# A change to a kernel

A Trainium2 kernel in raw Bass. Each change is traced through the code before it is run; then its result is given, and at the end why.

## The inputs

From the reference program:

~~~python
D_MODEL = 1024
BATCH = 1
SEQ = 512
DEPTH = 1
DEC_BATCH = 8
DEC_SEQ = 4
PAST_LEN = 2048
PAGE_SIZE = 128
EPS = 1e-6
N_MEM = 256
POOL_WINDOWS = (2, 4, 8, 16)
POOL_GROUP = 128
POOL_WIDTH = POOL_GROUP * len(POOL_WINDOWS)
POOL_HIST = max(POOL_WINDOWS) - 1
MLA_HEADS = 8
Q_LORA = 384
KV_LORA = 256
QK_NOPE = 64
QK_ROPE = 32
V_HEAD = 64
ROPE_BASE = 10000.0
ATTN_BLOCK = 128
X_HEADS = 4
X_HEAD_DIM = 128
X_WIDTH = X_HEADS * X_HEAD_DIM
N_BRANCH = 3
SPLITS = (POOL_WIDTH, Q_LORA, KV_LORA, QK_ROPE, X_WIDTH)
IN_WIDTH = sum(SPLITS) + N_BRANCH * D_MODEL
PEER_HEADS = 8
N_KEYS = 128
N_EXPERTS = N_KEYS * N_KEYS
PEER_QDIM = 256
PEER_HALF = PEER_QDIM // 2
PEER_TOPK = 16
PEER_CHUNK = 128
kernel_name = 'pool_mla_memory_peer_hybrid_step'
~~~

The reference program's inputs, by name, type and shape:

~~~text
x_prompt: float32 [1, 512, 1024]
x_sample: float32 [8, 4, 1024]
cache_kv_latent: float32 [1, 160, 128, 256]
cache_k_rope: float32 [1, 160, 128, 32]
state_pool: float32 [1, 8, 15, 512]
cache_mem_k: float32 [1, 8, 256, 4, 128]
cache_mem_v: float32 [1, 8, 256, 4, 128]
page_table: int32 [8, 16]
mem_prompt: float32 [1, 256, 1024]
attn_norm: float32 [1, 1024]
w_in: float32 [1, 1024, 4768]
q_norm: float32 [1, 384]
kv_norm: float32 [1, 256]
w_q_up: float32 [1, 384, 8, 96]
w_uk: float32 [1, 256, 8, 64]
w_uv: float32 [1, 256, 8, 64]
w_pool_grp: float32 [1, 4, 128, 128]
pool_scale: float32 [1, 512]
mem_norm: float32 [1, 1024]
w_mem_k: float32 [1, 1024, 4, 128]
w_mem_v: float32 [1, 1024, 4, 128]
w_pool_out: float32 [1, 512, 1024]
w_mla_out: float32 [1, 512, 1024]
w_x_out: float32 [1, 512, 1024]
w_o: float32 [1, 1024, 1024]
ffn_norm: float32 [1, 1024]
w_peer_q: float32 [1, 1024, 8, 256]
peer_k1: float32 [1, 128, 128]
peer_k2: float32 [1, 128, 128]
peer_u: float32 [1, 16384, 1024]
peer_v: float32 [1, 16384, 1024]
final_norm: float32 [1024]
~~~

## The kernel

This version passes the check below. Parts that the changes do not touch are left out, as marked.

~~~python
from contextlib import ExitStack
from itertools import chain as joined
import concourse.bass as bass
from concourse import mybir
from concourse.bass import DynSlice, IndirectOffsetOnAxis
ALU = mybir.AluOpType
ACT = mybir.ActivationFunctionType
F32 = mybir.dt.float32
U32 = mybir.dt.uint32
AX_X = mybir.AxisListType.X
P = 128
D = 1024
DK = D // P
EPS = 1e-6
NS = 32
NB = 8
TS = 4
SEQ = 512
NT = NS + SEQ
# ... lines 20 to 25 left out
H = 8
NOPE, ROPE, VD = 64, 32, 64
QD = NOPE + ROPE
QL, KL = 384, 256
XH, XD = 4, 128
PAGES, PAGE = 16, 128
PGRP = 2
LATW = KL + ROPE
OFF_U, OFF_CQ, OFF_CKV, OFF_KR, OFF_QX, OFF_G = 0, 512, 896, 1152, 1184, 1696
EH, NKEY, TOPK = 8, 128, 16
RING = 12
QUADS = P // 4
QJ = 2 * EH
# ... lines 39 to 48 left out
STREAM = [("qkv", 0, 256), ("qkv", 256, 256), ("qkv", 512, 160),
          ("u", 0, 256), ("u", 256, 256), ("qx", 0, 256), ("qx", 256, 256),
          ("mk", 0, 256), ("mk", 256, 256), ("mv", 0, 256), ("mv", 256, 256)]
WRING = 4
# ... lines 53 to 57 left out
        elif what in ("u", "qx"):
# ... lines 59 to 74 left out
    return out + [("v", TILES - 1, n) for n in range(NS)]
ORDER = gather_order()
# ... lines 77 to 104 stand in the diff
    def advance(self, tick):
        while self.done < len(TICKS) and TICKS[self.done] <= tick:
            next(self.units)
            self.done += 1
# ... lines 109 to 116 left out
    for n, (kind, q, h, _) in enumerate(ATT):
# ... lines 118 to 123 left out
def hybrid_step(nc, x_prompt, x_sample, cache_lat, cache_kr, state_pool, cache_mk, cache_mv, page_table,
# ... lines 125 to 128 left out
    with ExitStack() as ctx:
        sem = lambda name: ctx.enter_context(nc.semaphore(name))
        ARENA = 207 * 1024
        arena = ctx.enter_context(nc.sbuf_tensor("arena", [P, ARENA // 4], F32))
        bank = ctx.enter_context(nc.psum_tensor("bank", [P, 8, 512], F32))
        def at(kb, shape, dt=F32):
            n = 1
            for s in shape:
                n *= s
            a = int(kb * 256)
            assert a == kb * 256 and a + n <= ARENA // 4, (kb, shape)
            v = arena[:, a:a + n]
            if dt != F32:
                v = v.bitcast(dt)
            if len(shape) > 1:
                names = "abcd"[:len(shape)]
                v = v.rearrange(f"p ({' '.join(names)}) -> p {' '.join(names)}",
                                **{n: s for n, s in zip(names, shape)})
            return v
# ... lines 148 to 160 left out
        pagetab = at(4.25, [P], mybir.dt.int32)
# ... lines 162 to 169 left out
        xnT = at(20, [DK, NT])
        pyT = at(37, [4, NT])
        moT = at(45.5, [4, NT])
        xoT = at(54, [4, NT])
        qxT = at(62.5, [4, NT])
        qT = at(71, [H, NT])
        cT = at(88, [2, NT])
        krT = at(92.25, [NT])
        cqkv = at(94.5, [TILES, 672])
# ... lines 179 to 191 left out
        qnT = at(164.75, [3, NT])
        qtm = at(147.75, [2, 768])
        dT = at(155.75, [PG, NT])
        wpool = at(171.5, [PG, P])
        psum_a = at(164.75, [SEQ + HIST])
        psum_b = at(167, [SEQ + HIST])
        ssum_a = at(169.25, [NB, HIST + TS])
# ... lines 199 to 221 stand in the diff
        rmax, nm, alpha, psm = (at(104.65625 + 0.0625 * i, [STEPS]) for i in range(4))
        rnew, nmn, psn, lsum, lrec = (at(104.90625 + 0.0078125 * i, [2]) for i in range(5))
# ... lines 224 to 229 left out
        kT = at(115.75, [H, SEQ])
        vtm = at(131.75, [4, 512])
        mkT = at(139.75, [XH, MEM])
# ... lines 233 to 241 stand in the diff
        hall_a, hall_b = at(62.5, [2, D]), at(37, [3, D])
        hall = [hall_a[:, 0], hall_a[:, 1], hall_b[:, 0], hall_b[:, 1], hall_b[:, 2]]
        hn_a, hn_b = at(70.5, [2, D]), at(57, [D])
        hn = [hn_a[:, 0], hn_a[:, 1], hn_b, hn_a[:, 0], hn_a[:, 1]]
        hnT = xnT
        sc_a, sc_b = at(78.5, [2, QJ, NKEY]), at(49, [QJ, NKEY])
# ... lines 248 to 279 left out
        ld_const, ld_gain, ld_w, ld_state = sem("ld_const"), sem("ld_gain"), sem("ld_w"), sem("ld_state")
        zeroed = sem("zeroed")
        ld_x = [sem(f"ld_x{i}") for i in range(3)]
        sqrt_done, xs_done, xT_mm, xT_ev = map(sem, ("sqrt_done", "xs_done", "xT_mm", "xT_ev"))
        ld_ring = [sem(f"ld_ring{i}") for i in range(WRING)]
        st_mm, st_ev = sem("st_mm"), sem("st_ev")
        rstd_read, q_sqrt, q_norm_done, kr_done, c_mm, c_ev_d, c_ev_a = map(
            sem, ("rstd_read", "q_sqrt", "q_norm_done", "kr_done", "c_mm", "c_ev_d", "c_ev_a"))
        qu_mm, qu_ev, qu_rope, qt_mm, qt_ev = map(sem, ("qu_mm", "qu_ev", "qu_rope", "qt_mm", "qt_ev"))
        hi_mm, hi_ev, uo_mm, uo_ev, pool_d, pool_mm, pool_ev = map(
# ... lines 290 to 301 stand in the diff
            sem, ("mt_mm", "mt_ev", "ms_mm", "ms_max", "ms_exp", "mp_mm", "mp_ev", "mo_mm", "mo_ev",
                  "mx_mm", "mx_ev"))
        bank_zero = sem("bank_zero")
# ... lines 305 to 317 stand in the diff
         acc_free, hs_zero, ld_hs) = map(sem, (
            "tk_gap", "tk_exp", "id_next", "idt_mm", "idt_ev", "gelu_done", "w_done", "wt_mm", "z_zero", "z_done",
            "u_free", "v_free", "acc_free", "hs_zero", "ld_hs"))
        f_sqrt, f_out = sem("f_sqrt"), sem("f_out")
        h_in = sem("h_in")
        st_y = sem("st_y")
        stored, st_lat, st_pool = sem("stored"), sem("st_lat"), sem("st_pool")
        dve_chain, act_chain = sem("dve_chain"), sem("act_chain")
        block = ctx.enter_context(nc.Block())
        @block.sync
        def _(sp):
            n_store = 0
            def store(dst, src):
                nonlocal n_store
                n_store += 1
                sp.dma_start(dst, src).then_inc(stored, 16)
            def load_x(i):
                if i >= 3:
                    sp.wait_ge(xT_mm, 2 * (i - 2))
                dst = xin[:, i % 3]
                if i == 0:
                    sp.dma_start(dst[0:NS], x_sample.rearrange("b t d -> (b t) d")).then_inc(ld_x[0], 16)
# ... lines 340 to 378 left out
            sp.dma_start(pagetab[0:1], page_table.rearrange("(a b) n -> a (b n)", a=1)).then_inc(ld_gain, 16)
            sp.dma_start(hist[0:NB * HIST], state_pool[0].rearrange("b t c -> (b t) c")).then_inc(ld_state, 16)
# ... lines 381 to 391 left out
            for dst, src in ((lat_s[0].rearrange("b t c -> (b t) c"), cqkv[0:NS, 0, QL:QL + KL]),
                             (lat_p[0, 0].rearrange("(t p) c -> p t c", p=P), cqkv[:, 1:, QL:QL + KL]),
                             (kr_s[0].rearrange("b t c -> (b t) c"), krp[0:NS, 0, NOPE:QD]),
                             (kr_p[0, 0].rearrange("(t p) c -> p t c", p=P), krp[:, 1:, NOPE:QD])):
                sp.dma_start(dst, src).then_inc(st_lat, 16)
            sp.wait_ge(qu_mm, 2 * TILES)
            sp.dma_start(wpool[:], w_pool_grp[0].rearrange("g c d -> c g d")).then_inc(ld_pool, 16)
            sp.wait_ge(uo_ev, 2)
            for b in range(NB):
                sp.dma_start(pool_s[0, b, HIST - TS:HIST], uout[b * TS:(b + 1) * TS, 0]).then_inc(st_pool, 16)
# ... lines 402 to 487 stand in the diff
                    sp.wait_ge(ps_mm, STEPS)
# ... lines 489 to 504 stand in the diff
            sp.wait_ge(wo_ev, 20)
            for j in range(4):
# ... lines 507 to 515 left out
            sp.wait_ge(st_pool, 16 * (NB + 1))
# ... lines 517 to 519 left out
        def _(pool):
            pool.memset(ss[:], 1.0).then_inc(zeroed, 1)
            pool.memset(cqkv[:, 0], 0.0).then_inc(zeroed, 1)
            pool.memset(krp[:], 0.0).then_inc(zeroed, 1)
            pool.memset(uP[:, :, 0:HIST], 0.0).then_inc(zeroed, 1)
            pool.memset(eps[:], EPS).then_inc(zeroed, 1)
# ... lines 526 to 552 stand in the diff
                if s >= RING:
# ... lines 554 to 568 left out
        def _(pe):
            def turn(dst, src, n):
                return pe.transpose(dst, src, eye[0:n, 0:n])
            def sum_k(dst, lhs, rhs, n):
                for k in range(n):
                    last = pe.matmul(dst, lhs(k), rhs(k), start=(k == 0), stop=(k == n - 1))
                return last
# ... lines 576 to 709 left out
            def att_scores(u):
# ... lines 711 to 713 left out
                dst = bank[:, u % 3, 0:L]
# ... lines 715 to 718 left out
            def att_turn(u):
                L = ATT[u][3]
# ... lines 721 to 748 left out
            for u in range(len(ATT) + 5):
# ... lines 750 to 755 left out
                for g, (_, _, _, end) in enumerate(GROUPS):
                    if u - 5 == end:
# ... lines 758 to 796 stand in the diff
                            pe.matmul(bank[32 * j:32 * j + 32, 6, w:w + NS],
                                      qlat[:, c, 4 * a + j].rearrange("p h t -> p (h t)"), cnew[:, c],
# ... lines 799 to 830 stand in the diff
                for c in range(2):
                    last = turn(bank[:, 7, c * P:(c + 1) * P], olat[:, c * P:(c + 1) * P], P)
                last.then_inc(po_mm, 1)
# ... lines 834 to 851 left out
            def mem_out(b):
# ... lines 853 to 855 left out
                turn(bank[:, 7, 384:512], smo[:, b % 2], P).then_inc(mx_mm, 1)
# ... lines 857 to 865 left out
            def mem_values(b):
# ... lines 867 to 869 left out
                for m in range(2):
                    for h in range(XH):
                        last = pe.matmul(bank[32 * h:32 * h + TS, 7, 256:256 + XD], smpT[:, m, 32 * h:32 * h + TS],
                                         smem[b % 3][:, 1, m, h * XD:(h + 1) * XD], start=(m == 0), stop=(m == 1))
                last.then_inc(mo_mm, 1)
            def sample():
                pe.wait_ge(pq_ev, QJ)
                pe.wait_ge(sc_ev, QJ)
                page_turns(0)
# ... lines 879 to 899 stand in the diff
                                         wuvs[:, c, h * VD:(h + 1) * VD], start=(c == 0), stop=(c == 1))
# ... lines 901 to 903 left out
                for c in range(4):
                    last = turn(bank[:, 7, c * NS:(c + 1) * NS], osmp[0:NS, c * P:(c + 1) * P], NS)
# ... lines 906 to 922 left out
                pe.wait_ge(mx_ev, NB)
            def part(g):
                c0, w, tiles = PARTS[g]
                mine = slice(c0, c0 + w)
                if g == 1:
                    pe.wait_ge(pq_ev, QJ)
# ... lines 929 to 941 stand in the diff
                for q in range(4):
                    pe.wait_ge(ld_wo[q % 3], 16 * wo_loads(g, q))
                    for t, p in enumerate(tiles):
# ... lines 945 to 947 left out
                        sum_k(bank[0:n, 4 + r % 4, 0:256], lambda k: mgT[:, k, t * P:t * P + n],
                              lambda k: wo[:, q % 3, k], DK).then_inc(wo_mm, 1)
# ... lines 950 to 964 left out
                if g == 0:
                    pe.wait_ge(ld_keys, 32)
                    for a in range(2):
                        last = turn(bank[:, 7, a * P:(a + 1) * P], keys[:, a], P)
# ... lines 969 to 978 stand in the diff
                        pe.wait_ge(pq_ev, QJ * g + i + 1)
                        if i >= 2:
                            pe.wait_ge(sc_ev, QJ * g + i - 1)
                        if g == 0 and i == 0:
                            pe.wait_ge(key_ev, 1)
                        for t, p in enumerate(tiles):
# ... lines 985 to 989 left out
            def turn_ids(p):
# ... lines 991 to 993 left out
                turn(bank[:, 0, 0:P], idF[:, p % 2], P).then_inc(idt_mm, 1)
            def turn_weights(p):
# ... lines 996 to 998 left out
                turn(bank[:, 1, 0:P], wts[:], P).then_inc(wt_mm, 1)
# ... lines 1000 to 1028 left out
        def _(act):
# ... lines 1030 to 1035 left out
            def copy(dst, src, scale=1.0):
                return act.activation(dst, src, ACT.Copy, scale=scale)
# ... lines 1038 to 1112 left out
            for n in range(4):
                act.wait_ge(uk_mm, n + 1)
                copy(wukT[0:NOPE, 2 * n:2 * n + 2].rearrange("p a b -> p (a b)"), bank[0:NOPE, n]).then_inc(uk_ev, 1)
            act.wait_ge(ql_mm, 1)
            for c in range(2):
                src = bank[:, 4].rearrange("p (h c b t) -> p c b h t", h=H, c=2, b=NB)[:, c]
                copy(qlat[:, c], src).then_inc(ql_ev, 1)
# ... lines 1120 to 1123 left out
            def prompt_kv_out(n):
                act.wait_ge(kv_mm, n + 1)
                b = n % 4
                if n < H:
                    dst, r = kT[0:NOPE, n], NOPE
                elif n < H + 4:
                    dst, r = vtm[:, n - H], P
                else:
                    m = n - H - 4
                    dst, r = mkT[:, 2 * m:2 * m + 2].rearrange("p a b -> p (a b)"), P
# ... lines 1134 to 1140 stand in the diff
            for u in range(len(ATT) + 6):
                if u < len(ATT):
# ... lines 1143 to 1149 left out
                if 2 <= u <= len(ATT) + 1:
                    L = ATT[u - 2][3]
# ... lines 1152 to 1154 left out
                    copy(prbT[:, u % 2, 0:L // P].rearrange("p a b -> p (a b)"),
                         bank[:, 3 + u % 2, 0:L]).then_inc(at_te, 1)
                for g, (kind, q, _, end) in enumerate(GROUPS):
                    if u - 5 == end:
                        act.wait_ge(at_xm, g + 1)
                        dst = moT if kind == "mla" else xoT
                        copy(dst[:, :, cols(q + 1)], bank[:, 7].rearrange("p (c n) -> p c n", c=4)).then_inc(at_xe, 1)
            def turns_out(s):
                for u in range(5):
                    act.wait_ge(pt_mm, 5 * s + u + 1)
                    if s >= 1:
# ... lines 1166 to 1174 stand in the diff
                    if n >= 1:
                        act.wait_ge(ms_mm, n)
                    copy(smT[:, 2 * i:2 * i + 2].rearrange("p a b -> p (a b)"), bank[:, 4 + i]).then_inc(mt_ev, 1)
            def sample():
                act.wait_ge(id_next, 2)
# ... lines 1180 to 1200 stand in the diff
                        if g == HALVES - 1:
                            act.activation(probn[:, a], bank[:, 6, w:w + NS], ACT.Exp, scale=MLA_SCALE,
                                           bias=nm[:, s:s + 1], accum_out=psn[:, a:a + 1])
                        act.activation(prob[:, s % 2], bank[:, 6, 0:w], ACT.Exp, scale=MLA_SCALE, bias=nm[:, s:s + 1],
                                       accum_out=psm[:, s:s + 1]).then_inc(ps_exp, 1)
# ... lines 1206 to 1209 left out
                copy(moT[:, :, SEQ:NT], bank[:, 7, 0:4 * NS].rearrange("p (c n) -> p c n", c=4)).then_inc(sot_ev, 1)
                yield
                mem_out(0)
                for n in range(NB + 2):
                    if 1 <= n <= NB:
                        act.wait_ge(mp_mm, n)
                        if n >= 2:
                            act.wait_ge(mo_mm, n - 1)
                        copy(smpT.rearrange("p m r -> p (m r)"), bank[:, 7, 0:2 * P]).then_inc(mp_ev, 1)
# ... lines 1219 to 1233 left out
            def part(g):
                c0, w, tiles = PARTS[g]
                for n in range(MERGE):
                    done = MERGE * g + n
# ... lines 1238 to 1300 left out
            def spread(p):
# ... lines 1302 to 1307 left out
                dst = zw.rearrange("p (j i) c -> p j (i c)", j=4)[:, :, 0:33 * w - 32:33]
# ... lines 1309 to 1342 left out
        def _(dve):
# ... lines 1344 to 1357 left out
            def out_x(i):
                r = NS if i == 0 else P
                for c in range(2):
# ... lines 1361 to 1364 left out
                    dst = xnT[:, 4 * c:4 * c + 4, cols(i)] if i < TILES else \
# ... lines 1366 to 1384 left out
            def rope(dst, src, cos, sin, ta, tb):
# ... lines 1386 to 1400 left out
            for t in range(TILES):
                r = rows(t)
                dve.wait_ge(qu_ev, 2 * (t + 1))
                q = qtm[0:r, t % 2].rearrange("p (h e) -> p h e", h=H)[:, :, NOPE:QD]
                cs = [trig[0:r, t, 16 * k:16 * k + 16].unsqueeze(1).to_broadcast([r, H, 16]) for k in range(2)]
                dve.wait_ge(*((qu_rope, t) if t else (kr_done, 1)))
                rope(q, q, cs[0], cs[1], rot_a[0:r], rot_b[0:r]).then_inc(qu_rope, 1)
            for k, r in enumerate((NS, HIST)):
                dve.wait_ge(uo_mm, k + 1)
                dve.tensor_copy(uout[0:r, k], bank[0:r, 1 + k]).then_inc(uo_ev, 1)
# ... lines 1411 to 1419 stand in the diff
            last.then_inc(ql_ev, 1)
            dve.wait_ge(hi_ev, 1)
            dve.wait_ge(st_mm, len(UNITS))
            dve.wait_ge(qu_mm, 2 * TILES)
            for g in range(PG):
                n, w = HIST + SEQ, 2 << g
# ... lines 1426 to 1480 left out
            def gather_values(s):
                a, g = s // HALVES, s % HALVES
                dve.wait_ge(pv_mm, s + 1)
                dve.wait_ge(ps_exp, s + 1)
                part = bank[:, 7, 256:512]
                one = slice(s, s + 1)
                if g == 0:
                    if a >= 1:
                        dve.wait_ge(ol_done, a)
                    dve.tensor_copy(lsum[:, a:a + 1], psm[:, one])
                    link(dve.tensor_copy(acc[:], part))
                    dve.sem_inc(pv_ev, 1)
# ... lines 1493 to 1495 left out
                dve.sem_inc(pv_ev, 1)
                if g == HALVES - 1:
                    link(tt(lsum[:, a:a + 1], lsum[:, a:a + 1], psn[:, a:a + 1], ALU.add))
                    link(dve.reciprocal(lrec[:, a:a + 1], lsum[:, a:a + 1]))
                    if a >= 1:
                        dve.wait_ge(po_mm, a)
                    ts(olat[:], acc[:], lrec[:, a:a + 1], None, ALU.mult).then_inc(ol_done, 1)
            def values_out(a):
                dve.wait_ge(po_mm, a + 1)
                for c in range(2):
# ... lines 1506 to 1515 stand in the diff
                    yield
                    if s >= 1:
                        gather_values(s - 1)
                    yield
                values_out(1)
                yield
                dve.wait_ge(so_mm, 1)
                dve.tensor_copy(osmp[0:NS], bank[0:NS, 6]).then_inc(so_ev, 1)
# ... lines 1524 to 1528 left out
                for n in range(NB + 2):
# ... lines 1530 to 1534 left out
                    if 1 <= n <= NB:
# ... lines 1536 to 1538 left out
                        dve.wait_ge(mo_mm, b + 1)
                        if b >= 2:
                            dve.wait_ge(mx_mm, b - 1)
                        ts(smo[:, b % 2], bank[:, 7, 256:256 + XD], mrec[:, b:b + 1], None, ALU.mult).then_inc(mo_ev, 1)
                    yield
# ... lines 1544 to 1550 stand in the diff
                    if g == 1 and n == 0:
                        dve.wait_ge(wo_mm, 8)
# ... lines 1553 to 1558 left out
                    dve.wait_ge(mg_ev, done + 1)
                    yield
                dve.wait_ge(ld_hall, 16 if g == 0 else 48)
                for q in range(4):
                    for t, p in enumerate(tiles):
                        r, n = 8 * g + q * len(tiles) + t, rows((p + 1) % TILES)
                        dve.wait_ge(wo_mm, r + 1)
                        mine = hall[p][0:n, 256 * q:256 * q + 256]
                        tt(mine, mine, bank[0:n, 4 + r % 4, 0:256], ALU.add).then_inc(wo_ev, 1)
# ... lines 1568 to 1594 left out
            def pick(n):
# ... lines 1596 to 1619 left out
                for side, pos, dst in ((0, selaf, e1), (1, selbf, e2)):
                    step(tt(onehot[:], pos.rearrange("p a b -> p (a b)").unsqueeze(2).to_broadcast([P, 32, 16]),
                            iota16.unsqueeze(1).to_broadcast([P, 32, 16]), ALU.is_equal))
                    for h in range(2):
                        mine = onehot[:, 16 * h:16 * h + 16]
# ... lines 1625 to 1629 left out
                mine = slice(32 * q, 32 * q + 32)
# ... lines 1631 to 1655 left out
            def weights(p):
# ... lines 1657 to 1660 left out
                mine = tt(wts[:, 0:w], act_g[:, 0:w], gates[:, p % 2, 0:w], ALU.mult)
# ... lines 1662 to 1720 left out
def shape_constants():
# ... lines 1722 to 1728 left out
    smask = np.full((NS, NB, NS), -1.0e30, f)
# ... lines 1730 to 1757 left out
    for i, shape in enumerate(_OUTS):
# ... lines 1759 to 1762 left out
~~~

## The check

Each version is built for the chip and then run in the instruction-level simulator with its race detector on. The run must end, and the outputs must be finite and agree with the reference within bounds. A version can fail by a data race, a semaphore race, a deadlock, NaN or inf, wrong values, a read of memory that it has not written, or a refusal by the build. The simulator fills memory that was never written with NaN and refuses most reads of bytes that still belong to an earlier tile.

## Change 1, to the kernel above

~~~diff
--- before.py
+++ after.py
@@ -77,28 +77,29 @@
 PLACE = {entry: s for s, entry in enumerate(ORDER)}
 PARTS = ((0, 256, (0, 1)), (256, 288, (2, 3, 4)))
 MERGE = 3 * DK
+MPAIRS = MERGE // 2
 LAG = 4
 HALVES = PAGES // PGRP
 STEPS = 2 * HALVES
-def own_pages(s):
-    mine = [(j, k) for j in range(4) for k in range(PGRP)]
-    return (mine, []) if s < 2 else (mine[0:6], mine[6:])
+ROWS = P // NS
 def background_ticks():
     u0, u1 = PLACE["u", 0, 0], PLACE["u", 1, 0]
-    ticks = [u0 + 3 + 2 * i for i in range(3 * (STEPS + 1))]
-    ticks += [u0 + 106 + 2 * i for i in range(3)]
-    ticks += [u0 + 113 + 9 * i // 4 for i in range(2 * (NB + 2))]
-    ticks += [u0 + 160 + 23 * h // 10 for h in range(2 * MERGE)]
-    ticks += [u1 + 17 + 2 * r for r in range(12)]
-    ticks += [u1 + 43 + 2 * t for t in range(3)]
-    ticks += [u1 + 50 + 5 * t // 2 for t in range(3)]
-    ticks += [u1 + 58 + 14 * j // 5 for j in range(QJ + 2)]
+    ticks = [u0 + 3 + 25 * i // 12 for i in range(3 * (STEPS + 1))]
+    ticks += [u0 + 109 + 2 * i for i in range(3)]
+    ticks += [u0 + 116 + 9 * i // 4 for i in range(2 * (NB + 2))]
+    ticks += [u0 + 162 + 11 * h // 4 for h in range(2 * MERGE)]
+    ticks += [u1 + 38 + 11 * r // 4 for r in range(12)]
+    ticks += [u1 + 73 + 2 * t for t in range(3)]
+    ticks += [u1 + 80 + 5 * t // 2 for t in range(3)]
+    ticks += [u1 + 88 + 4 * j for j in range(QJ + 2)]
     return ticks
 TICKS = background_ticks()
 def wo_loads(g, q):
     return 2 * g + q // 3 + 1 if q % 3 == 0 else g + 1
-def pq_loads(g, j):
-    return (3 if j % 6 < 4 else 2) * g + j // 6 + 1
+def pq_loads(g, jj):
+    return (3 if jj % 3 < 2 else 2) * g + jj // 3 + 1
+def merge_unit(n):
+    return n // 2, n % 2, 2 * (n // 6) + n % 2, n // 2 % 3
 class Background:
     def __init__(self, units):
         self.units, self.done = units, 0
@@ -199,23 +200,23 @@
         ssum_b = at(170, [NB, HIST + TS])
         wukT = at(45.5, [H, KL])
         qlat = at(6, [2, NB, H, TS])
-        qrot = at(8, [2, H, TS])
-        krn = at(8.25, [NS])
-        cnew = at(8.375, [2, NS])
-        cnewt = at(8.625, [KL])
-        smask = at(9.625, [2, NS])
+        qrot = at(8, [NB, H, TS])
+        krn = at(9, [NS])
+        cnew = at(9.125, [2, NS])
+        cnewt = at(118, [KL])
+        smask = at(9.375, [2, NS])
         qxs = at(19.25, [XH, NS])
-        paged = [119, 163, 172]
-        lat = [at(a, [4, PGRP, KL]) for a in paged]
-        rop = [at(a + 8, [PGRP, P]) for a in paged]
-        latT = at(105, [4, 2, PGRP * P])
-        ropT = at(113, [PGRP * P])
-        prob = at(128, [2, PGRP * P])
-        probT = at(130, [PGRP, P])
-        newT = at(131, [P])
-        probn = at(131.5, [2, NS])
-        acc = at(132, [KL])
-        olat = at(133, [KL])
+        paged = [119, 127, 163, 171]
+        lat = [at(a, [PGRP, ROWS, KL]) for a in paged]
+        rop = [at(179 + i, [PGRP, ROWS, ROPE]) for i in range(4)]
+        latT = at(105, [2, PGRP, ROWS, P])
+        ropT = at(113, [PGRP, P])
+        prob = at(183, [2, PGRP * P])
+        probT = at(185, [PGRP * ROWS, NS])
+        probn = at(186, [2, NS])
+        newT = at(186.25, [NS])
+        acc = at(117, [KL])
+        olat = at(116, [KL])
         olatT = at(114, [2, H, NB, TS])
         osmp = at(116, [512])
         wuvs = at(105, [2, 512])
@@ -233,9 +234,9 @@
         prb = at(144, [3, 512])
         prbT = at(150, [2, 4, P])
         otm = at(154, [2, 512])
-        wmg = at(163, [4, 12, P])
+        wmg = at(163, [2, 12, 2 * P])
         wo = at(163, [3, DK, 256])
-        wpq = at(163, [6, DK, P])
+        wpq = at(163, [3, DK, 2 * P])
         mgT = at(105, [DK, 288])
         sig = at(114, [2, 288])
         qp = at(116.25, [2, 288])
@@ -290,12 +291,11 @@
             sem, ("hi_mm", "hi_ev", "uo_mm", "uo_ev", "pool_d", "pool_mm", "pool_ev"))
         ld_pool = sem("ld_pool")
         uk_mm, uk_ev, ql_mm, ql_ev = map(sem, ("uk_mm", "uk_ev", "ql_mm", "ql_ev"))
-        ld_page = [sem(f"ld_page{i}") for i in range(3)]
-        ld_pagp = [sem(f"ld_pagp{i}") for i in range(3)]
+        ld_page = [sem(f"ld_page{i}") for i in range(4)]
         ld_smem = [sem(f"ld_smem{i}") for i in range(3)]
         ld_wuv = sem("ld_wuv")
-        pt_mm, pt_ev, ps_mm, ps_max, ps_exp, pp_mm, pp_ev, pv_mm, pv_ev, ol_done, po_mm, po_ev = map(
-            sem, ("pt_mm", "pt_ev", "ps_mm", "ps_max", "ps_exp", "pp_mm", "pp_ev",
+        pt_mm, pt_ev, ps_mm, ps_max, ps_exp, pp_ev, pv_mm, pv_ev, ol_done, po_mm, po_ev = map(
+            sem, ("pt_mm", "pt_ev", "ps_mm", "ps_max", "ps_exp", "pp_ev",
                   "pv_mm", "pv_ev", "ol_done", "po_mm", "po_ev"))
         so_mm, so_ev, sot_mm, sot_ev = map(sem, ("so_mm", "so_ev", "sot_mm", "sot_ev"))
         (mt_mm, mt_ev, ms_mm, ms_max, ms_exp, mp_mm, mp_ev, mo_mm, mo_ev, mx_mm, mx_ev) = map(
@@ -305,13 +305,13 @@
         kv_mm, kv_ev, krk_done = sem("kv_mm"), sem("kv_ev"), sem("krk_done")
         (at_mm, at_max, at_exp, at_tm, at_te, at_pv, at_oe, at_xm, at_xe) = map(
             sem, ("at_mm", "at_max", "at_exp", "at_tm", "at_te", "at_pv", "at_oe", "at_xm", "at_xe"))
-        ld_mg, mg0 = ld_ring, [16 * len(range(i, len(STREAM), WRING)) for i in range(4)]
+        ld_mg, mg0 = ld_ring, [16 * len(range(i, len(STREAM), WRING)) for i in range(2)]
         mg_gate, mg_mm, mg_sig, mg_ev = sem("mg_gate"), sem("mg_mm"), sem("mg_sig"), sem("mg_ev")
         ld_wo = [sem(f"ld_wo{i}") for i in range(3)]
         ld_hall, wo_mm, wo_ev = sem("ld_hall"), sem("wo_mm"), sem("wo_ev")
         hn_rep, h_sqrt, h_norm, hT_mm, hT_ev = map(sem, ("hn_rep", "h_sqrt", "h_norm", "hT_mm", "hT_ev"))
         ld_keys, key_mm, key_ev = sem("ld_keys"), sem("key_mm"), sem("key_ev")
-        ld_pq = [sem(f"ld_pq{i}") for i in range(6)]
+        ld_pq = [sem(f"ld_pq{i}") for i in range(3)]
         pq_mm, pq_ev, sc_mm, sc_ev = map(sem, ("pq_mm", "pq_ev", "sc_mm", "sc_ev"))
         land = [sem(f"land{i}") for i in range(RING)]
         (tk_gap, tk_exp, id_next, idt_mm, idt_ev, gelu_done, w_done, wt_mm, z_zero, z_done, u_free, v_free,
@@ -402,86 +402,89 @@
             sp.dma_start(pool_p[0, 0], uout[0:HIST, 1]).then_inc(st_pool, 16)
             sp.wait_ge(qt_mm, 2 * TILES)
             def load_pages(s):
-                i, a, g = s % 3, s // HALVES, s % HALVES
-                if s >= 3:
-                    sp.wait_ge(pv_mm, s - 2)
-                elif s >= 1:
+                i, a, g = s % 4, s // HALVES, s % HALVES
+                if s >= 4:
+                    sp.wait_ge(pv_mm, s - 3)
+                elif s == 0:
                     sp.wait_ge(pq_mm, QJ)
                 for j in range(4):
                     n = (4 * a + j) * PAGES + g * PGRP
-                    ks = [k for jj, k in own_pages(s)[0] if jj == j]
-                    if not ks:
-                        continue
+                    mine = slice(NS * j, NS * j + NS)
                     _, pages = nc.values_load_multi_w_load_instructions(
-                        pagetab[0:1, n:n + len(ks)], engines=[mybir.EngineType.SP], min_val=0,
+                        pagetab[0:1, n:n + PGRP], engines=[mybir.EngineType.SP], min_val=0,
                         max_val=cache_lat.shape[1] - 1)
-                    for k, page in zip(ks, pages):
-                        sp.dma_start(lat[i][:, j, k],
-                                     cache_lat[0][DynSlice(page, 1)].rearrange("a p c -> (a p) c")).then_inc(
+                    for k, page in enumerate(pages):
+                        sp.dma_start(lat[i][mine, k].rearrange("p i c -> p (i c)"),
+                                     cache_lat[0][DynSlice(page, 1)].rearrange("a (p i) c -> (a p) (i c)", i=ROWS)).then_inc(
                             ld_page[i], 16)
-                        sp.dma_start(rop[i][:, k, ROPE * j:ROPE * (j + 1)],
-                                     cache_kr[0][DynSlice(page, 1)].rearrange("a p c -> (a p) c")).then_inc(
+                        sp.dma_start(rop[i][mine, k].rearrange("p i c -> p (i c)"),
+                                     cache_kr[0][DynSlice(page, 1)].rearrange("a (p i) c -> (a p) (i c)", i=ROWS)).then_inc(
                             ld_page[i], 16)
             def load_memory(b):
                 if b < 3:
-                    sp.wait_ge(pv_mm, (STEPS - 2, STEPS - 1, STEPS - 1)[b])
+                    sp.wait_ge(pv_mm, (STEPS - 1, STEPS, STEPS)[b])
                 else:
                     sp.wait_ge(mo_mm, b - 2)
                     sp.wait_ge(mt_mm, 2 * (b - 2))
                 for k, src in enumerate((cache_mk, cache_mv)):
                     sp.dma_start(smem[b % 3][:, k], src[0, b].rearrange("(m p) h e -> p m (h e)", p=P)).then_inc(
                         ld_smem[b % 3], 16)
-            def load_merge(g, n):
-                f, i = n // 3, n % 3
-                if n >= 4:
-                    sp.wait_ge(mg_mm, MERGE * g + n - 3)
+            def load_merge(g, m):
+                f2, i = m // 3, m % 3
+                if m >= 2:
+                    sp.wait_ge(mg_mm, MERGE * g + 2 * m - 2)
                 elif g == 0:
                     sp.wait_ge(pool_mm, 2 * PG)
                     sp.wait_ge(pool_d, PG)
                 else:
-                    sp.wait_ge(mo_mm, (NB - 1, NB, NB, NB - 2)[n])
+                    sp.wait_ge(mo_mm, NB)
                     sp.wait_ge(mt_mm, 2 * NB)
-                c = OFF_G + i * D + f * P
+                c = OFF_G + i * D + 2 * f2 * P
                 wout = (w_pool_out, w_mla_out, w_x_out)[i]
-                sp.dma_start(wmg[:, n % 4, 0:8], w_in[0][:, c:c + P].rearrange("(k p) n -> p k n", p=P)).then_inc(
-                    ld_mg[n % 4], 16)
-                sp.dma_start(wmg[:, n % 4, 8:12],
-                             wout[0][:, f * P:(f + 1) * P].rearrange("(k p) n -> p k n", p=P)).then_inc(
-                    ld_mg[n % 4], 16)
+                sp.dma_start(wmg[:, m % 2, 0:8], w_in[0][:, c:c + 2 * P].rearrange("(k p) n -> p k n", p=P)).then_inc(
+                    ld_mg[m % 2], 16)
+                sp.dma_start(wmg[:, m % 2, 8:12],
+                             wout[0][:, 2 * f2 * P:2 * (f2 + 1) * P].rearrange("(k p) n -> p k n", p=P)).then_inc(
+                    ld_mg[m % 2], 16)
             def load_wo(g, q):
                 if q < 3:
-                    sp.wait_ge(mg_mm, MERGE * g + 22 + q)
+                    sp.wait_ge(mg_mm, MERGE * g + (22, 24, 24)[q])
                 else:
                     sp.wait_ge(wo_mm, 8 * g + len(PARTS[g][2]))
                 sp.dma_start(wo[:, q % 3], w_o[0][:, 256 * q:256 * q + 256].rearrange("(k p) n -> p k n", p=P)).then_inc(
                     ld_wo[q % 3], 16)
-            wq = w_peer_q[0].rearrange("(k p) h (a c) -> p k (h a) c", p=P, a=2)
-            def load_queries(g, j):
-                if j < 6:
-                    sp.wait_ge(wo_mm, 8 * g + (j // 2 + 2) * len(PARTS[g][2]))
-                else:
-                    sp.wait_ge(pq_mm, QJ * g + j - 5)
-                sp.dma_start(wpq[:, (j + 2) % 6], wq[:, :, j]).then_inc(ld_pq[j % 6], 16)
-            for n in range(4):
-                load_merge(0, n)
+            wq = w_peer_q[0].rearrange("(k p) h c -> p k h c", p=P)
+            def load_queries(g, jj):
+                if jj < 3:
+                    sp.wait_ge(wo_mm, 8 * g + (jj + 2) * len(PARTS[g][2]))
+                else:
+                    sp.wait_ge(pq_mm, QJ * g + 2 * jj - 4)
+                sp.dma_start(wpq[:, (jj + 1) % 3], wq[:, :, jj]).then_inc(ld_pq[jj % 3], 16)
+            for m in range(2):
+                load_merge(0, m)
             sp.wait_ge(at_mm, len(ATT))
             sp.wait_ge(at_pv, len(ATT))
             sp.wait_ge(at_xm, len(GROUPS))
             sp.wait_ge(st_lat, 16 * 4)
             sp.wait_ge(st_pool, 16 * (NB + 1))
-            load_merge(0, 4)
+            load_merge(0, 2)
             sp.dma_start(hall_a[:], x_prompt[0, 0:2 * P].rearrange("(t p) d -> p t d", p=P)).then_inc(ld_hall, 16)
             sp.dma_start(keys[:, 0], peer_k1[0]).then_inc(ld_keys, 16)
             sp.dma_start(keys[:, 1], peer_k2[0]).then_inc(ld_keys, 16)
-            for n in range(5, MERGE):
-                load_merge(0, n)
+            for m in range(3, MPAIRS):
+                load_merge(0, m)
             for q in range(4):
                 load_wo(0, q)
-            for j in range(QJ):
-                load_queries(0, j)
+            for jj in range(EH):
+                load_queries(0, jj)
             sp.wait_ge(ld_gain, 16 * 13)
             for s in range(STEPS):
                 load_pages(s)
+                if s == 2:
+                    sp.wait_ge(sc_ev, QJ)
+                    for j in range(4):
+                        sp.dma_start(cnewt[NS * j:NS * j + NS],
+                                     lat_s[0].rearrange("b t c -> (b t) c")).then_inc(ld_wuv, 16)
             for b in range(NB):
                 load_memory(b)
                 if b == 2:
@@ -489,16 +492,16 @@
                     sp.dma_start(wuvs[:], w_uv[0].rearrange("(k p) h e -> p k (h e)", p=P)).then_inc(ld_wuv, 16)
             sp.wait_ge(pv_mm, STEPS)
             sp.dma_start(gfin[:], final_norm.rearrange("(a d) -> a d", a=1).to_broadcast([P, D])).then_inc(ld_gain, 16)
-            for n in range(MERGE):
-                load_merge(1, n)
+            for m in range(MPAIRS):
+                load_merge(1, m)
             for q in range(3):
                 load_wo(1, q)
             sp.wait_ge(mg_mm, 2 * MERGE)
             sp.dma_start(hall_b[:, 0:2], x_prompt[0, 2 * P:4 * P].rearrange("(t p) d -> p t d", p=P)).then_inc(ld_hall, 16)
             sp.dma_start(hall_b[0:NS, 2], x_sample.rearrange("b t d -> (b t) d")).then_inc(ld_hall, 16)
             load_wo(1, 3)
-            for j in range(QJ):
-                load_queries(1, j)
+            for jj in range(EH):
+                load_queries(1, jj)
             sp.wait_ge(f_out, 1)
             sp.dma_start(y_p[0, 0:P], hall[0]).then_inc(st_y, 16)
             sp.wait_ge(hs_zero, 1)
@@ -526,27 +529,9 @@
             def gather(s, table, ix):
                 pool.indirect_dma_start(out=ring[s % RING], out_offset=None, in_=table[0],
                                         in_offset=IndirectOffsetOnAxis(ap=ix, axis=0)).then_inc(land[s % RING], 16)
-            def load_pages(s):
-                i, a, g = s % 3, s // HALVES, s % HALVES
-                if s >= 3:
-                    pool.wait_ge(pv_mm, s - 2)
-                n = (4 * a + 3) * PAGES + g * PGRP
-                _, pages = nc.values_load_multi_w_load_instructions(
-                    pagetab[0:1, n:n + PGRP], engines=[mybir.EngineType.Pool], min_val=0, max_val=cache_lat.shape[1] - 1)
-                for (j, k), page in zip(own_pages(s)[1], pages):
-                    pool.dma_start(lat[i][:, j, k],
-                                   cache_lat[0][DynSlice(page, 1)].rearrange("a p c -> (a p) c")).then_inc(
-                        ld_pagp[i], 16)
-                    pool.dma_start(rop[i][:, k, ROPE * j:ROPE * (j + 1)],
-                                   cache_kr[0][DynSlice(page, 1)].rearrange("a p c -> (a p) c")).then_inc(
-                        ld_pagp[i], 16)
             for s, (kind, p, n) in enumerate(ORDER):
                 if s == 0:
                     pool.wait_ge(stored, 16 * 3)
-                    pool.wait_ge(pq_mm, QJ)
-                    pool.wait_ge(ld_gain, 16 * 13)
-                if (s - 9) % 6 == 0 and 2 <= (s - 9) // 6 < STEPS:
-                    load_pages((s - 9) // 6)
                 if s == 130:
                     pool.wait_ge(po_mm, 2)
                     pool.memset(zw[:], 0.0).then_inc(z_zero, 1)
@@ -758,39 +743,38 @@
                         att_out(g)
             pe.wait_ge(at_xe, len(GROUPS))
             def page_turns(s):
-                i = s % 3
-                for queue, which in ((0, ld_page), (1, ld_pagp)):
-                    count = sum(len(own_pages(t)[queue]) for t in range(i, s + 1, 3))
-                    if count:
-                        pe.wait_ge(which[i], 32 * count)
+                i = s % 4
+                pe.wait_ge(ld_page[i], 16 * 16 * (s // 4 + 1))
                 for u in range(5):
                     n = 5 * s + u
                     if n >= 2:
                         pe.wait_ge(pt_ev, n - 1)
-                    for k in range(2 * PGRP if u < 4 else PGRP):
-                        if u < 4:
-                            c, page = k // PGRP, k % PGRP
-                            src = lat[i][:, u, page, c * P:(c + 1) * P]
-                        else:
-                            src = rop[i][:, k]
-                        last = turn(bank[:, 4 + n % 2, k * P:(k + 1) * P], src, P)
+                    if u < 4:
+                        c, page = u // PGRP, u % PGRP
+                        for r in range(ROWS):
+                            last = turn(bank[:, 4 + n % 2, r * P:(r + 1) * P], lat[i][:, page, r, c * P:(c + 1) * P], P)
+                    else:
+                        for k in range(PGRP):
+                            last = turn(bank[:, 4 + n % 2, k * P:(k + 1) * P],
+                                        rop[i][:, k].rearrange("p r c -> p (r c)"), P)
                     last.then_inc(pt_mm, 1)
             def page_scores(s):
                 a, g = s // HALVES, s % HALVES
                 pe.wait_ge(pt_ev, 5 * (s + 1))
                 if s >= 1:
                     pe.wait_ge(ps_exp, s)
-                if s == HALVES:
-                    pe.wait_ge(pp_ev, s)
                 w = PGRP * P
                 for c in range(2):
                     for j in range(4):
                         pe.matmul(bank[32 * j:32 * j + 32, 6, 0:w], qlat[:, c, 4 * a + j].rearrange("p h t -> p (h t)"),
-                                  latT[:, j, c], start=(c == 0), stop=False)
-                for j in range(4):
-                    rope = slice(32 * j, 32 * j + 32)
-                    last = pe.matmul(bank[rope, 6, 0:w], qrot[rope, a].rearrange("p h t -> p (h t)"), ropT[rope],
-                                     start=False, stop=True)
+                                  latT[:, c, :, :, 32 * j:32 * j + 32].rearrange("p k r q -> p (k r) q"),
+                                  start=(c == 0), stop=False)
+                for r in range(ROWS):
+                    for j in range(4):
+                        turned = slice(32 * r, 32 * r + 32)
+                        dst = bank[32 * j:32 * j + 32, 6, 0:w].rearrange("p (k r q) -> p k r q", k=PGRP, r=ROWS)[:, :, r]
+                        last = pe.matmul(dst, qrot[turned, 4 * a + j].rearrange("p h t -> p (h t)"),
+                                         ropT[turned, :, 32 * j:32 * j + 32], start=False, stop=(r == ROWS - 1))
                 if g == HALVES - 1:
                     for c in range(2):
                         for j in range(4):
@@ -799,32 +783,29 @@
                                       start=(c == 0), stop=False)
                     for j in range(4):
                         rope = slice(32 * j, 32 * j + 32)
-                        last = pe.matmul(bank[rope, 6, w:w + NS], qrot[rope, a].rearrange("p h t -> p (h t)"), krn[rope],
-                                         start=False, stop=True)
+                        last = pe.matmul(bank[rope, 6, w:w + NS], qrot[rope, 4 * a + j].rearrange("p h t -> p (h t)"),
+                                         krn[rope], start=False, stop=True)
                 last.then_inc(ps_mm, 1)
-            def page_probs(s):
-                a, g = s // HALVES, s % HALVES
-                pe.wait_ge(ps_exp, s + 1)
+            def page_values(s):
+                i, a, g = s % 4, s // HALVES, s % HALVES
+                pe.wait_ge(pp_ev, s + 1)
                 if s >= 1:
                     pe.wait_ge(pv_ev, s)
                 if s == HALVES:
                     pe.wait_ge(po_ev, 1)
+                if g == HALVES - 1:
+                    pe.wait_ge(ld_wuv, 64)
                 for k in range(PGRP):
-                    last = turn(bank[:, 7, k * P:(k + 1) * P], prob[:, s % 2, k * P:(k + 1) * P], P)
-                if g == HALVES - 1:
-                    last = turn(bank[0:NS, 6, 3 * P:4 * P], probn[:, a], P)
-                last.then_inc(pp_mm, 1)
-            def page_values(s):
-                i, a, g = s % 3, s // HALVES, s % HALVES
-                pe.wait_ge(pp_ev, s + 1)
-                for k in range(PGRP):
-                    for j in range(4):
-                        last = pe.matmul(bank[32 * j:32 * j + 32, 7, 256:512], probT[:, k, 32 * j:32 * j + 32],
-                                         lat[i][:, j, k], start=(k == 0), stop=(k == PGRP - 1 and g < HALVES - 1))
+                    for r in range(ROWS):
+                        for j in range(4):
+                            mine = slice(32 * j, 32 * j + 32)
+                            last = pe.matmul(bank[mine, 7, 256:512], probT[mine, k * ROWS + r], lat[i][mine, k, r],
+                                             start=(k == 0 and r == 0),
+                                             stop=(k == PGRP - 1 and r == ROWS - 1 and g < HALVES - 1))
                 if g == HALVES - 1:
                     for j in range(4):
-                        last = pe.matmul(bank[32 * j:32 * j + 32, 7, 256:512], newT[0:NS, 32 * j:32 * j + 32],
-                                         cnewt[0:NS], start=False, stop=True)
+                        mine = slice(32 * j, 32 * j + 32)
+                        last = pe.matmul(bank[mine, 7, 256:512], newT[mine], cnewt[mine], start=False, stop=True)
                 last.then_inc(pv_mm, 1)
             def page_out(a):
                 pe.wait_ge(ol_done, a + 1)
@@ -879,21 +860,19 @@
                 for s in range(STEPS + 1):
                     if s == HALVES + 1:
                         page_out(0)
-                    if s >= 1:
-                        page_probs(s - 1)
                     if s < STEPS:
                         page_scores(s)
                     yield
+                    if s >= 1:
+                        page_values(s - 1)
+                    yield
                     if s + 1 < STEPS:
                         page_turns(s + 1)
-                    yield
-                    if s >= 1:
-                        page_values(s - 1)
                     yield
                 page_out(1)
                 yield
                 pe.wait_ge(po_ev, 2)
-                pe.wait_ge(ld_wuv, 16)
+                pe.wait_ge(ld_wuv, 80)
                 for h in range(H):
                     for c in range(2):
                         last = pe.matmul(bank[0:NS, 6, h * VD:(h + 1) * VD], olatT[:, c, h].rearrange("p b t -> p (b t)"),
@@ -929,13 +908,15 @@
                     pe.wait_ge(sc_ev, QJ)
                 for n in range(MERGE):
                     done, b = MERGE * g + n, 4 + 2 * (n % 2)
-                    src = (pyT, moT, xoT)[n % 3]
-                    pe.wait_ge(ld_mg[n % 4], mg0[n % 4] + 32 * (MERGE // 4 * g + n // 4 + 1))
+                    m, side, f, i = merge_unit(n)
+                    src, cut = (pyT, moT, xoT)[i], slice(side * P, side * P + P)
+                    if side == 0:
+                        pe.wait_ge(ld_mg[m % 2], mg0[m % 2] + 32 * (MPAIRS // 2 * g + m // 2 + 1))
                     if done >= 2:
                         pe.wait_ge(mg_ev, done - 1)
-                    sum_k(bank[:, b, 0:w], lambda k: wmg[:, n % 4, k], lambda k: xnT[:, k, mine], DK).then_inc(mg_gate, 1)
-                    yield
-                    sum_k(bank[:, b + 1, 0:w], lambda k: wmg[:, n % 4, 8 + k], lambda k: src[:, k, mine],
+                    sum_k(bank[:, b, 0:w], lambda k: wmg[:, m % 2, k, cut], lambda k: xnT[:, k, mine], DK).then_inc(mg_gate, 1)
+                    yield
+                    sum_k(bank[:, b + 1, 0:w], lambda k: wmg[:, m % 2, 8 + k, cut], lambda k: src[:, k, mine],
                           4).then_inc(mg_mm, 1)
                     yield
                 pe.wait_ge(mg_ev, MERGE * (g + 1))
@@ -969,10 +950,11 @@
                     last.then_inc(key_mm, 1)
                 for j in range(QJ + 2):
                     if j < QJ:
-                        pe.wait_ge(ld_pq[j % 6], 16 * pq_loads(g, j))
+                        jj, cut = j // 2, slice(j % 2 * P, j % 2 * P + P)
+                        pe.wait_ge(ld_pq[jj % 3], 16 * pq_loads(g, jj))
                         if j >= 2:
                             pe.wait_ge(pq_ev, QJ * g + j - 1)
-                        sum_k(bank[:, 4 + j % 2, 0:w], lambda k: wpq[:, (j + 2) % 6, k], lambda k: hnT[:, k, mine],
+                        sum_k(bank[:, 4 + j % 2, 0:w], lambda k: wpq[:, (jj + 1) % 3, k, cut], lambda k: hnT[:, k, mine],
                               DK).then_inc(pq_mm, 1)
                     if j >= 2:
                         i = j - 2
@@ -1134,7 +1116,6 @@
                 copy(dst, bank[0:r, b]).then_inc(kv_ev, 1)
             act.wait_ge(uo_mm, 2)
             copy(cnew[:], cT[:, :, SEQ:NT])
-            copy(cnewt[0:NS], cqkv[0:NS, 0, QL:QL + KL])
             copy(qxs[:], qxT[:, :, SEQ:NT])
             for n in range(KV_UNITS):
                 prompt_kv_out(n)
@@ -1166,9 +1147,9 @@
                         act.wait_ge(ps_mm, s)
                     src = bank[:, 4 + (5 * s + u) % 2]
                     if u < 4:
-                        copy(latT[:, u].rearrange("p a b -> p (a b)"), src).then_inc(pt_ev, 1)
+                        copy(latT[:, u // PGRP, u % PGRP].rearrange("p a b -> p (a b)"), src).then_inc(pt_ev, 1)
                     else:
-                        copy(ropT[:], src[:, 0:PGRP * P]).then_inc(pt_ev, 1)
+                        copy(ropT.rearrange("p a b -> p (a b)"), src[:, 0:PGRP * P]).then_inc(pt_ev, 1)
             def mem_out(n):
                 for i in range(2):
                     act.wait_ge(mt_mm, 2 * n + i + 1)
@@ -1180,21 +1161,14 @@
                 turns_out(0)
                 for s in range(STEPS + 1):
                     a, g = s // HALVES, s % HALVES
-                    if s >= 1:
-                        act.wait_ge(pp_mm, s)
-                        if s >= 2:
-                            act.wait_ge(pv_mm, s - 1)
-                        if (s - 1) % HALVES == HALVES - 1:
-                            copy(newT[0:NS], bank[0:NS, 6, 3 * P:4 * P])
-                        copy(probT.rearrange("p a b -> p (a b)"), bank[:, 7, 0:PGRP * P]).then_inc(pp_ev, 1)
+                    yield
                     yield
                     if s + 1 < STEPS:
                         turns_out(s + 1)
-                    yield
                     if s < STEPS:
                         act.wait_ge(ps_max, s + 1)
                         if s >= 2:
-                            act.wait_ge(pp_mm, s - 1)
+                            act.wait_ge(pp_ev, s - 1)
                         if g >= 1:
                             act.activation(alpha[:, s:s + 1], nm[:, s - 1:s], ACT.Exp, scale=-1.0, bias=nm[:, s:s + 1])
                         w = PGRP * P
@@ -1411,9 +1385,7 @@
             dve.wait_ge(qt_ev, 2 * TILES)
             for j in range(4):
                 mine = slice(32 * j, 32 * j + 32)
-                for a in range(2):
-                    b = 4 * a + j
-                    dve.tensor_copy(qrot[mine, a], qT[NOPE:QD, :, SEQ + b * TS:SEQ + (b + 1) * TS])
+                dve.tensor_copy(qrot[mine], qT[NOPE:QD, :, SEQ:NT].rearrange("p h (b t) -> p b h t", t=TS))
             dve.wait_ge(c_ev_a, TILES)
             for j in range(4):
                 last = dve.tensor_copy(krn[32 * j:32 * j + 32], krT[NOPE:QD, SEQ:NT])
@@ -1506,10 +1478,20 @@
                     last = dve.tensor_copy(olatT[:, c, :, 4 * a:4 * a + 4], bank[:, 7, c * P:(c + 1) * P].rearrange(
                         "p (j h t) -> p h j t", j=4, h=H))
                 last.then_inc(po_ev, 1)
+            def turn_probs(s):
+                a, g = s // HALVES, s % HALVES
+                dve.wait_ge(ps_exp, s + 1)
+                if s >= 1:
+                    dve.wait_ge(pv_mm, s)
+                if g == HALVES - 1:
+                    dve.transpose(newT[:], probn[:, a])
+                dve.transpose(probT.rearrange("p a b -> p (a b)"), prob[:, s % 2]).then_inc(pp_ev, 1)
             def sample():
                 for s in range(STEPS + 1):
                     if s == HALVES + 1:
                         values_out(0)
+                    if s >= 1:
+                        turn_probs(s - 1)
                     yield
                     if s < STEPS:
                         largest(s)
@@ -1544,7 +1526,7 @@
             def part(g):
                 c0, w, tiles = PARTS[g]
                 for n in range(MERGE):
-                    done, f, i = MERGE * g + n, n // 3, n % 3
+                    done, (_, _, f, i) = MERGE * g + n, merge_unit(n)
                     yield
                     dve.wait_ge(mg_sig, done + 1)
                     dve.wait_ge(mg_mm, done + 1)
~~~

### Trace

1. The diff in order.
- Constants: `own_pages` goes, `ROWS`=4, `MPAIRS`=12, new ticks, `pq_loads(g, jj)`, `merge_unit`.
- Arena: `qrot` grows to 1 KiB, `krn`/`cnew`/`smask` shift, `cnewt` goes to 118, four page slots, new `latT`, `ropT`, `prob`, `probT`, `newT`, `acc`, `olat`; `wmg`, `wpq` regrouped.
- Semaphores: four `ld_page`, no `ld_pagp` or `pp_mm`, two merge slots, three `ld_pq`.
- SP: all page loads, `cnewt` from `lat_s`, paired merge and query loads. Pool: page loads and two waits gone.
- PE: turns, scores (banks 4 to 6), values (bank 7), merge, queries. ACT: no probability copies. DVE: `qrot` copy, `turn_probs`, merge indices.

2. Arena in KiB. `latT` is 2·2·4·128 floats = 8: 105-113. `ropT` 113-114, `olatT` 114-116, `olat` 116-117, `acc` 117-118, `cnewt` 118-119. Slots: 119-127, 127-135, 163-171, 171-179. `rop` 179-183, `prob` 183-185, `probT` 185-186, `probn` to 186.25, `newT` to 186.375. Live sample tiles do not overlap. Small area: `qlat` 6-8, `qrot` 8-9, `krn` to 9.125, `cnew` to 9.375, `smask` to 9.625. An alias in left-out lines cannot be excluded, but none is printed.

3. Does `cnewt` collide with `qp` (116.25-118.5)? SP waits `sc_ev` >= 16 before the four `cnewt` DMAs at s=2, so the group 0 score reads of `qp` are done. `acc` and `olat` are written after page values, and PE starts `sample` with `pe.wait_ge(sc_ev, QJ)`. The source `lat_s` was stored earlier, and SP passed `st_lat` >= 64. Closed.

4. Page counts: each s has 4·2·2 = 16 DMAs, 256 increments; PE waits `16 * 16 * (s // 4 + 1)`: 256 at s=0, 512 at s=4, 1024 at s=15. Reuse at s=4 waits `pv_mm` >= 1, and s=15 waits 12, exactly values(11). Slots 2 and 3 sit under `wpq` (163-187), released by `pq_mm` >= 16 at s=0.

5. Index mapping. Partition 32j+q, row r of `lat` holds page row 4q+r. The turn for `u = 2c + page` writes columns r·128+(32j+q), and ACT copies it to `latT[:, c, page]`. Scores slice 32j:32j+32 and give columns (k r q). `rop` turned puts (r c) on partitions, so `ropT[32r:32r+32, k, 32j:...]` meets `qrot[turned, 4a + j]`; `qrot` has all eight samples on each quadrant. Output `[:, :, r]` addresses (k, q), 64 columns. The order agrees.

6. Can a bank 6 rope write be lost? The c=0 matmuls use `start=True` over all 256 columns, and the later ones accumulate. The new-token group starts at column 256 only after the page sums end, so cleared bits do no harm. Four row tiles now add into one bank and quadrant, r outer, j inner. The Trainium skill's PSUM page says two TensorE writes from different row tiles into one bank × quadrant can collide on hardware; here three matmuls stand between each pair. The TensorE page states that matmuls start and complete in program order. This stays the riskiest access, though nothing printed shows the check rejecting it.

7. Probabilities. The Trainium skill's VectorE page gives DVE transposes as independent 32×32 blocks. Block (j, k·4+r) of `prob` becomes `probT[32j+q, 4k+r, h·t]`, matching `lat[i][mine, k, r]`. `newT[mine]` is (new token, h·t) against `cnewt[mine]`, the 32 rows repeated per quadrant. Operands are SBUF fp32 with 32-multiple sizes. Row tile j goes only to column tile j.

8. Step order, slots A, B, C. PE: scores(s), values(s-1), turns(s+1). ACT: empty, empty, turns out then exp(s). DVE: turn_probs(s-1), largest(s), gather_values(s-1). Three slots on each.
- s=1: scores need `pt_ev` 10 and `ps_exp` 1, ACT slot C of s=0; values(0) needs `pp_ev` 1, DVE slot A.
- s=9: page_out(0) needs `ol_done` 1 from step 8 slot C; values_out(0) follows in DVE slot A; values(8) waits `po_ev` 1.
- s=15: exp waits `pp_ev` 14, so `prob[1]` of step 13 is turned.
- s=16: turn_probs(15) waits `ps_exp` 16 and `pv_mm` 15, so `probT` is free.
No cycle. The removed `pp_ev` wait at HALVES guarded a bank 6 turn that no longer exists. Bank 7 values wait `pv_ev`, which follows the DVE read.

9. Does `ld_wuv` mix increments? Four `cnewt` loads make 64, awaited at s=7. `wuvs` is issued at b==2, after `load_memory(1)` waited `pv_mm` >= 16, hence after both 64 waits; the final wait is 80. Closed.

10. Merge: unit n=0 gives (0,0,f0,i0), n=7 gives m=3, side 1, f=3, i=0, n=23 gives m=11, f=7, i=2. Load m=3 has f2=1, columns 256 to 511, and cut 128:256 is f=3. Reuse at m=2 waits `mg_mm` 2; m=11 waits 20. `mg0` is 48 for rings 0 and 1; the wait adds 32·(6g+m//2+1), which fits two DMAs each. The left-out DVE accumulation uses f and i by name.

11. `wo` slots are 8 KiB from 163: q=0 waits 22, q=1 and 2 wait 24, covering wmg halves 163-175 and 175-187. Queries: jj=0 in slot 1 waits 2 tile groups, jj=2 in slot 0 waits 4; jj=3 waits `pq_mm` 2. Per group the `ld_pq` counts are 3, 3, 2, as `pq_loads` says.

12. Later loads: memory waits `pv_mm` 15, 16, 16, matching slot 2 last read at s=14 and slot 3, `rop`, `prob`, `probT` at s=15. Merge group 1 waits all `mo_mm` and `mt_mm`. Pool's lost `ld_gain` wait went with its `pagetab` reads; its ring gather needs ids whose wait is in left-out lines.

13. Ticks: unit counts are unchanged (51, 3, 20, 48, 12, 3, 3, 18). The last query tick moves from u1+105 to u1+156. Whether a left-out pick of tile 2 sits earlier is not printed. `po_mm` 2 comes near u0+109, before Pool's s=130.

14. Forecast: a pass is likelier. The riskiest access is the four-row-tile accumulation in bank 6, closed by PE program order; the later tick end is the other residue.

Verdict before the run: it passes the check (chance of passing: 72 in 100).

### Result

The version failed with a data race.

~~~text
PsumBankConflict: PSUM bank conflict (core 0): PE WRITE(bank) and the earlier PE WRITE(bank) both use PSUM bank 6, partitions 0-31, and nothing orders them: the earlier instruction is PE instruction #1413 and engine PE is only synchronized with PE instructions through #1404. PSUM collision: two Tensor Engine matmuls from different row tiles (stationary operands at SBUF partitions 0 and 32, tiling mode 32x32) write the same PSUM bank quadrant (partitions 0-31 and 0-31) without ordering. The PE array runs different row tiles of one tiling mode concurrently; on trn2 this is NRT error 1004 (PSUM_COLLISION) at 4 or more fp32 columns per matmul and silently wrong sums at 1-2 columns.
Prior Instruction I-9090 :  PE Matmult out=[dt.float32@bank_set+3072:[[4096, 32], [128, 2], [1, 32]]] in=[dt.float32@arena_set+28928:[[52992, 32], [128, 2], [1, 32]], dt.float32@arena_set+2048:[[52992, 32], [1, 32]]] start_tensor_calc=False stop_tensor_calc=False tile_size=(32, 32) tile_position=(0, 0) 
Current Instruction I-9094 :  PE Matmult out=[dt.float32@bank_set+3104:[[4096, 32], [128, 2], [1, 32]]] in=[dt.float32@arena_set+1724672:[[52992, 32], [128, 2], [1, 32]], dt.float32@arena_set+1697792:[[52992, 32], [1, 32]]] start_tensor_calc=False stop_tensor_calc=False tile_size=(32, 32) tile_position=(32, 0) 
~~~

## Trying a fix

Step 6 found the bank 6 access but closed it by program order. PE #1413 is r=0, j=0; I-9094 is r=1, j=0, on one quadrant from row tiles 0 and 32, after a wait reaching only #1404. A PE semaphore must separate the passes; `krn` needs it too.

~~~diff
--- before.py
+++ after.py
@@ -293,4 +293,5 @@
         uk_mm, uk_ev, ql_mm, ql_ev = map(sem, ("uk_mm", "uk_ev", "ql_mm", "ql_ev"))
         ld_page = [sem(f"ld_page{i}") for i in range(4)]
+        rope_mm = sem("rope_mm")
         ld_smem = [sem(f"ld_smem{i}") for i in range(3)]
         ld_wuv = sem("ld_wuv")
@@ -770,10 +771,15 @@
                                   latT[:, c, :, :, 32 * j:32 * j + 32].rearrange("p k r q -> p (k r) q"),
                                   start=(c == 0), stop=False)
-                for r in range(ROWS):
+                for t in range(ROWS):
+                    if t >= 1:
+                        pe.wait_ge(rope_mm, (ROWS - 1) * s + t)
                     for j in range(4):
+                        r = (j + 1 + t) % ROWS
                         turned = slice(32 * r, 32 * r + 32)
                         dst = bank[32 * j:32 * j + 32, 6, 0:w].rearrange("p (k r q) -> p k r q", k=PGRP, r=ROWS)[:, :, r]
                         last = pe.matmul(dst, qrot[turned, 4 * a + j].rearrange("p h t -> p (h t)"),
-                                         ropT[turned, :, 32 * j:32 * j + 32], start=False, stop=(r == ROWS - 1))
+                                         ropT[turned, :, 32 * j:32 * j + 32], start=False, stop=(t == ROWS - 1))
+                    if t < ROWS - 1:
+                        last.then_inc(rope_mm, 1)
                 if g == HALVES - 1:
                     for c in range(2):
~~~

Each pass now waits for the last matmul of the previous pass, at 3s + t with three increments per step. Every quadrant still meets all four row tiles. The last pass uses row tile j on quadrant j, so `krn` at the same row tile needs no further wait. The self-waits add no cycle, and one semaphore replaces several removed ones. The remaining risk is a hidden later fault in the regrouped loads, the DVE transposes or the later ticks. Chance of passing: 72 in 100.

The patched version passed the check.

The run confirms the `rope_mm` waits as a cure in the simulator; the patched version was not run on a chip. They give up the overlap between the four passes, while the page layout stays. The forecast's "Each pass now waits" holds only for `t >= 1`. The cause's "`krn` needs it too" was not shown by a run of its own: no run tested the rotated order `(j + 1 + t) % ROWS` alone.

## Why change 1 failed

The check's message gives the deciding rule, and so does the Trainium skill's PSUM page: different row tiles of one tiling mode must be synchronised per bank and quadrant, disjoint columns included. Each matmul writes 2·32 = 64 fp32 columns, above the measured threshold of 4 for error 1004, so a chip can raise that error too. Before the change, `qrot[rope, a]` with `ropT[rope]` gave each quadrant one row tile.

The trace in hindsight. Step 6 cited the PSUM rule, then answered "here three matmuls stand between each pair" and leaned on "matmuls start and complete in program order". Those three matmuls are r=0 with j=1 to 3, other column tiles of the same row tile, and none is a wait. Start and completion order does not prevent overlap: the TensorE page shows tiles of different row groups starting about 4 ns apart and running together.

"nothing printed shows the check rejecting it" closed the step on an absence, although the check names a race detector. The four row tiles write disjoint columns, each adding only to the latent scores, but the collision goes by bank and quadrant all the same.

Step 7 had the safe form in hand, "Row tile j goes only to column tile j", but step 6 was not held to it. Step 14 repeated the false closure. The patched version keeps the four row tiles per quadrant and puts a completion wait between the passes, which program order did not supply.

To carry over. When a change regroups small-K matmuls, list row tile (stationary start partition) against bank and output quadrant. Two row tiles of one tiling mode on the same bank and quadrant need a real synchronisation between them, even with disjoint columns, and in-order issue or completion does not supply it.
